# A change to a kernel

A Trainium2 kernel in Tile. Each change is traced through the code before it is run; then its result is given, and at the end why.

## The inputs

From the reference program:

~~~python
D_MODEL = 1024
BATCH = 1
SEQ = 256
DEPTH = 2
N_MIXERS = 2
N_HEADS = 16
HEAD_DIM = 64
ATTN_WIDTH = N_HEADS * HEAD_DIM
NSA_KV_GROUPS = 4
NSA_Q_PER_GROUP = N_HEADS // NSA_KV_GROUPS
CMP_BLOCK = 32
CMP_STRIDE = 16
CMP_HIDDEN = 2 * HEAD_DIM
SLC_BLOCK = 64
SLC_TOPK = 16
WINDOW = 512
FORCE_SCORE = 1.0e4
NSA_IN_COLS = ATTN_WIDTH + 6 * NSA_KV_GROUPS * HEAD_DIM + 3 * N_HEADS
FOX_IN_COLS = 3 * ATTN_WIDTH + N_HEADS
FOX_F_BIAS_INIT = 3.0
Q_BLOCK = 128
ROPE_THETA = 10000.0
PEER_HEADS = 8
PEER_N_KEYS = 128
PEER_N_EXPERTS = PEER_N_KEYS * PEER_N_KEYS
PEER_QUERY_DIM = 256
PEER_TOPK = 16
PEER_TOKEN_CHUNK = 128
RMS_EPS = 1e-6
NEG_INF = -1e30
kernel_name = 'hybrid_nsa_fox_peer'
~~~

The reference program's inputs, by name, type and shape:

~~~text
x: float32 [1, 256, 1024]
l0_attn_norm: float32 [1024]
l0_w_in: float32 [1024, 2608]
l0_cmp_pe_k: float32 [4, 32, 64]
l0_cmp_w1_k: float32 [4, 32, 64, 128]
l0_cmp_w2_k: float32 [4, 128, 64]
l0_cmp_pe_v: float32 [4, 32, 64]
l0_cmp_w1_v: float32 [4, 32, 64, 128]
l0_cmp_w2_v: float32 [4, 128, 64]
l0_w_out: float32 [1024, 1024]
l0_ffn_norm: float32 [1024]
l0_peer_wq: float32 [1024, 2048]
l0_peer_keys: float32 [8, 2, 128, 128]
l0_peer_u: float32 [16384, 1024]
l0_peer_v: float32 [16384, 1024]
l1_attn_norm: float32 [1024]
l1_w_in: float32 [1024, 3088]
l1_f_bias: float32 [16]
l1_w_out: float32 [1024, 1024]
l1_ffn_norm: float32 [1024]
l1_peer_wq: float32 [1024, 2048]
l1_peer_keys: float32 [8, 2, 128, 128]
l1_peer_u: float32 [16384, 1024]
l1_peer_v: float32 [16384, 1024]
final_norm: float32 [1024]
~~~

## The kernel

This version passes the check below. Parts that the changes do not touch are left out, as marked.

~~~python
import numpy as np
from contextlib import ExitStack
import concourse.bass as bass
import concourse.tile as tile
from concourse import mybir
from concourse._compat import with_exitstack
F32 = mybir.dt.float32
F32R = mybir.dt.float32r
F16 = mybir.dt.float16
BF16 = mybir.dt.bfloat16
U32 = mybir.dt.uint32
AF = mybir.ActivationFunctionType
ALU = mybir.AluOpType
AX = mybir.AxisListType
P = 128
S = 256
D = 1024
NB = 128
NEG = -1.0e30
FMIN = -3.0e38
GSC = 32768.0
EPS = 1e-6
RSK = 0.703952253
G0 = 20
NE = 64
LC = 16384
CAND_N = [16, 8, 5, 4, 3, 2, 2, 2]
CAND_START = [0, 16, 24, 29, 33, 36, 38, 40] + list(range(42, 50))
NCAND = 50
NSA_TILES = [(0, 512), (512, 512), (1024, 512), (1536, 512), (2048, 256), (2304, 304)]
FOX_TILES = [(0, 512), (512, 512), (1024, 512), (1536, 512), (2048, 512), (2560, 512)]
@with_exitstack
def body(ctx, tc, A, out):
    nc = tc.nc
    V, ACT, PE, GP, SP = nc.vector, nc.scalar, nc.tensor, nc.gpsimd, nc.sync
    const = ctx.enter_context(tc.tile_pool(name="const", bufs=1))
    arena = const.tile([P, LC], F32, name="arena")
    xh = const.tile([P, 8, S], F32R, name="xh")
    xl = const.tile([P, 8, S], F32R, name="xl")
    ident = const.tile([P, P], F32, name="ident")
    identb = const.tile([P, P], BF16, name="identb")
    maskb = const.tile([P, P], BF16, name="maskb")
    iota = const.tile([P, P, 4], F16, name="iota")
    dram = ctx.enter_context(tc.tile_pool(name="dram", bufs=1, space=bass.MemoryType.DRAM))
    big = ctx.enter_context(tc.tile_pool(name="big", bufs=1))
    ustr = ctx.enter_context(tc.tile_pool(name="ustr", bufs=2))
    vst = ctx.enter_context(tc.tile_pool(name="vst", bufs=2))
    sm = ctx.enter_context(tc.tile_pool(name="sm", bufs=2))
    ps = ctx.enter_context(tc.tile_pool(name="ps", bufs=2, space=bass.MemoryType.PSUM))
    def view(v, shape):
        if len(shape) > 1:
            names = "abcde"[:len(shape)]
            v = v.rearrange("p (" + " ".join(names) + ") -> p " + " ".join(names),
                            **{k: s for k, s in zip(names[1:], shape[1:])})
        return v
    def ar(off, *shape, dt=None):
        v = arena[:, off:off + int(np.prod(shape))]
        return view(v.bitcast(dt) if dt is not None else v, shape)
    cnt = [0]
    def tl(pool, tag, shape, dt=F32, bufs=2):
        cnt[0] += 1
        t = pool.tile([P] + list(shape), dt, tag=tag, bufs=bufs, name=f"{tag}_{cnt[0]}")
        return t
    def pst(tag, bufs=2):
        return tl(ps, tag, [512], bufs=bufs)
    def smt(tag, shape, dt=F32, bufs=2):
        return tl(sm, tag, shape, dt, bufs)
    def t4k(*shape, dt=F32):
        return tl(vst, "vhl", shape, dt, 3)
    def t2k(*shape, dt=F32):
        return tl(vst, "vraw", shape, dt, 3)
    HB = 10240
    h = ar(HB, 2, D)
    h_dram = tl(dram, "hd", [2, D], bufs=1)
    def h_out():
        SP.dma_start(h_dram, h)
    def h_in(src=None):
        SP.dma_start(h, h_dram if src is None else src)
    xsrc = A["x"].rearrange("(t p) d -> p t d", p=P)
    for tt in range(2):
        SP.dma_start(h[:, tt], xsrc[:, tt])
    ACT.dma_start(ident, A["ident"])
    V.tensor_copy(identb, ident)
    GP.iota(iota, pattern=[[1, P], [0, 4]], base=0, channel_multiplier=0, allow_small_or_imprecise_dtypes=True)
    mtmp = t2k(P)
    ACT.dma_start(mtmp, A["cmask"])
    V.tensor_copy(maskb, mtmp)
    def split(raw, hi, lo, eng=None):
        ACT.copy(hi, raw)
        (eng or V).tensor_tensor(lo, raw, hi.bitcast(F32), ALU.subtract)
    def rstd_of(tt, junk):
        ss = smt("ss", [2])
        for nh in range(2):
            ACT.activation(junk[:, nh * 512:nh * 512 + 512], h[:, tt, nh * 512:nh * 512 + 512], AF.Square, accum_out=ss[:, nh:nh + 1])
        w, wk, y0, a, z, e, p = (smt(f"r{i}", [1]) for i in range(7))
        sh = smt("sh", [1], U32)
        V.tensor_scalar(w, ss[:, 0:1], ss[:, 1:2], EPS * D, ALU.add, ALU.add)
        V.tensor_scalar(sh, w.bitcast(U32), 1, None, ALU.logical_shift_right)
        V.tensor_scalar(y0.bitcast(U32), sh, -1.0, float(0x5F1FFFF9), ALU.mult, ALU.add)
        V.tensor_scalar(wk, w, RSK * RSK, None, ALU.mult)
        V.tensor_scalar(a, y0, y0, w, ALU.mult, ALU.mult)
        V.tensor_scalar(z, a, -2.38924456, y0, ALU.add, ALU.mult)
        V.tensor_scalar(e, z, z, wk, ALU.mult, ALU.mult)
        V.tensor_scalar(p, e, 0.375, -1.25, ALU.mult, ALU.add)
        V.tensor_scalar(p, p, e, 1.875, ALU.mult, ALU.add)
        rs = smt("rs", [1])
        V.tensor_scalar(rs, p, z, -RSK * float(D) ** 0.5, ALU.mult, ALU.mult)
        return rs
    def gain_in(gi):
        g = t4k(D)
        SP.dma_start(g, A["gains"][gi:gi + 1, :].broadcast_to((P, D)))
        return g
    def norm_T(tt, gain, y_off):
        y = ar(y_off + tt * D, D)
        rs = rstd_of(tt, y)
        for nh in range(2):
            cs = slice(nh * 512, nh * 512 + 512)
            V.scalar_tensor_tensor(y[:, cs], h[:, tt, cs], rs, gain[:, cs], ALU.mult, ALU.mult)
            pt = pst("h")
            for c in range(4):
                PE.transpose(pt[:, c * P:(c + 1) * P], y[:, (nh * 4 + c) * P:(nh * 4 + c + 1) * P], ident)
            for c in range(0, 4, 2):
                src = pt[:, c * P:(c + 2) * P].rearrange("p (c t) -> p c t", c=2)
                cc = nh * 4 + c
                hi = xh[:, cc:cc + 2, tt * P:(tt + 1) * P]
                ACT.copy(hi, src)
                V.tensor_tensor(xl[:, cc:cc + 2, tt * P:(tt + 1) * P], src, hi.bitcast(F32), ALU.subtract)
    ring = [0]
    def w_half(HL, src, n, eng=None):
        i = ring[0] % 3
        ring[0] += 1
        raw = ar(i * 2048, 4, 512)[:, :, :n]
        hi = view(HL[:, i * 4096:i * 4096 + 2048], (4, 512))[:, :, :n]
        lo = view(HL[:, i * 4096 + 2048:i * 4096 + 4096], (4, 512))[:, :, :n]
        SP.dma_start(raw, src)
        for c in range(0, 4, 2):
            split(raw[:, c:c + 2], hi[:, c:c + 2], lo[:, c:c + 2], eng)
        return hi, lo
    def proj_mm(o, n, half, tt, sh, sl, wh, wl):
        tsl = slice(tt * P, (tt + 1) * P)
        for c in range(4):
            cc = half * 4 + c
            PE.matmul(o[:, :n], sh[:, cc, tsl], wh[:, c], start=cc == 0, stop=False)
            PE.matmul(o[:, :n], sh[:, cc, tsl], wl[:, c], start=False, stop=False)
            PE.matmul(o[:, :n], sl[:, cc, tsl], wh[:, c], start=False, stop=cc == 7)
    def proj_tok(HL, src, n, sh, sl, between=None, first=False):
        o = [pst("m", bufs=4), pst("m", bufs=4)]
        halves = [src[:, half * 4:half * 4 + 4, :] for half in range(2)]
        if first:
            ws = [w_half(HL, x, n, GP) for x in halves]
            for tt in range(2):
                for half in range(2):
                    proj_mm(o[tt], n, half, tt, sh, sl, *ws[half])
            return o
        for half in range(2):
            wh, wl = w_half(HL, halves[half], n)
            for tt in range(2):
                proj_mm(o[tt], n, half, tt, sh, sl, wh, wl)
            if between:
                between()
        return o
    def out_proj(HL, w, oh, ol, gi):
        gain = gain_in(gi)
        o = [[pst("m", bufs=4) for _ in range(2)] for _ in range(2)]
        half_in = lambda i: w_half(HL, w[i // 2][:, i % 2 * 4:i % 2 * 4 + 4, :], 512)
        ws = [half_in(0)]
        for tt in range(2):
            proj_mm(o[tt][0], 512, 0, tt, oh, ol, *ws[0])
        ws += [half_in(i) for i in range(1, 4)]
        for tt in range(2):
            for i in range(1, 4):
                proj_mm(o[tt][i // 2], 512, i % 2, tt, oh, ol, *ws[i])
            for nh in range(2):
                hs = h[:, tt, nh * 512:(nh + 1) * 512]
                V.tensor_tensor(hs, o[tt][nh], hs, ALU.add)
            norm_T(tt, gain, 0)
        h_out()
    def nsa():
        HL = tl(big, "E", [16384], F32R, 1)
        oh = view(HL[:, 12288:14336], (8, S))
        ol = view(HL[:, 14336:16384], (8, S))
        TOK, XO, SO = 10240, 12288, 14336
        qT = ar(6144, 8, S)
        kT = ar(8192, 2, 2, S)
        vt = ar(9216, 2, 2, 256)
        tok = ar(TOK, 2, 2, 4, P)
        X = ar(XO, 2, 16, 4, 16)
        small = ar(SO, 2048)
        gates = small[:, 0:96].rearrange("p (t c) -> p t c", t=2)
        kcT = small[:, 96:128].rearrange("p (g c) -> p g c", g=2)
        vc = small[:, 128:192]
        pe2 = small[:, 192:320].rearrange("p (k g j) -> p k g j", k=2, g=4)
        mc = small[:, 320:384].rearrange("p (k t c) -> p k t c", k=2, t=2)
        w2 = small[:, 384:896].rearrange("p (k g d) -> p k g d", k=2, g=4)
        hidb = small[:, 1024:1536].rearrange("p (k d) -> p k d", k=4)
        tabs = small[:, 1536:2048].rearrange("p (i t e) -> p i t e", i=4, t=2)
        SP.dma_start(tabs, A["rope"])
        SP.dma_start(pe2, A["pe2"])
        SP.dma_start(mc, A["mcmp"])
        SP.dma_start(w2, A["w2"])
        wsrc = {}
        for off, n in NSA_TILES:
            wsrc[off] = A["w_in0"][:, off * 8:(off + n) * 8].rearrange("p (c n) -> p c n", c=8)
        def rope(src, nh, ti, tt, dst, dup=1):
            s3 = src.rearrange("p (h e) -> p h e", e=64)
            ab = t4k(2, 512)
            a = ab[:, 0, :nh * 64].rearrange("p (h e) -> p h e", e=64)
            b = ab[:, 1, :nh * 64].rearrange("p (h e) -> p h e", e=64)
            cs = tabs[:, 2 * ti, tt, :]
            sn = tabs[:, 2 * ti + 1, tt, :]
            V.tensor_tensor(a, s3, cs.unsqueeze(1).broadcast_to((P, nh, 64)), ALU.mult)
            V.tensor_tensor(b[:, :, :32], s3[:, :, 32:], sn[:, :32].unsqueeze(1).broadcast_to((P, nh, 32)), ALU.mult)
            V.tensor_tensor(b[:, :, 32:], s3[:, :, :32], sn[:, 32:].unsqueeze(1).broadcast_to((P, nh, 32)), ALU.mult)
            if dup == 1:
                V.tensor_tensor(dst, a, b, ALU.add)
            else:
                d4 = dst.rearrange("p h (u e) -> p h u e", u=2)
                for u in range(2):
                    V.tensor_tensor(d4[:, :, u], a, b, ALU.add)
        o = proj_tok(HL, wsrc[0], 512, xh, xl, first=True)
        for tt in range(2):
            rope(o[tt][:, :256], 4, 1, tt, tok[:, tt, 0], dup=2)
            t4 = tok[:, tt, 1].rearrange("p g (u e) -> p g u e", u=2)
            for u in range(2):
                ACT.copy(t4[:, :, u], o[tt][:, 256:512].rearrange("p (g e) -> p g e", e=64))
        o = proj_tok(HL, wsrc[512], 512, xh, xl)
        for tt in range(2):
            kf = t2k(4, P)
            rope(o[tt], 8, 1, tt, kf.rearrange("p b (u e) -> p (b u) e", u=2))
            pt = pst("g")
            for b in range(4):
                PE.transpose(pt[:, b * P:(b + 1) * P], kf[:, b], ident)
            ACT.copy(kT.rearrange("p g b t -> p b g t")[:, :, :, tt * P:(tt + 1) * P],
                     pt.rearrange("p (b g t) -> p b g t", b=2, g=2))
        for kv in range(2):
# ... lines 236 to 287 left out
        def q_tile(qi, off):
            o = proj_tok(HL, wsrc[off], 512, xh, xl, step)
            for tt in range(2):
                qf = t2k(4, P)
                rope(o[tt], 8, 0, tt, qf.rearrange("p b (u e) -> p (b u) e", u=2))
                pt = pst("g")
                for b in range(4):
                    PE.transpose(pt[:, b * P:(b + 1) * P], qf[:, b], ident)
                ACT.copy(qT[:, qi * 4:qi * 4 + 4, tt * P:(tt + 1) * P], pt.rearrange("p (b t) -> p b t", b=4))
        q_tile(0, 1024)
        q_tile(1, 1536)
        o = proj_tok(HL, wsrc[2048], 256, xh, xl, step)
        for tt in range(2):
            ACT.copy(vt[:, tt, 0], o[tt][:, :256])
        o = proj_tok(HL, wsrc[2304], 304, xh, xl, step)
        for tt in range(2):
            ACT.copy(vt[:, tt, 1], o[tt][:, :256])
            ACT.activation(gates[:, tt], o[tt][:, 256:304], AF.Sigmoid)
        step()
        pc = ar(XO, 2, 16, 32)
        pcT = ar(XO + 1024, 4, S)
        GP.memset(ar(XO, 1024), 0.0)
        for tt in range(2):
            p3 = pc[:, tt, :, :15]
            for s in range(2):
                sc = pst("h")
                s3 = sc[:, :P].rearrange("p (i c) -> p i c", c=16)
                for j in range(8):
# ... lines 316 to 337 left out
        for j in range(8):
# ... lines 339 to 341 left out
            for qt in range(2):
                K = P * (qt + 1)
# ... lines 344 to 377 left out
            for b in range(2):
                for s in range(2):
                    rows = slice(64 * s, 64 * s + 64)
                    g = g01 + 2 * s
                    gs = slice(64 * g, 64 * g + 64)
                    PE.matmul(po[rows, :S], vt[:, 0, b, gs], PT0[:, s, b, :], start=False, stop=False, tile_position=(0, 64 * s))
                    PE.matmul(po[rows, P:S], vt[:, 1, b, gs], PT1[:, s, b, :], start=False, stop=b == 1, tile_position=(0, 64 * s))
            ACT.copy(oh[:, j], po[:, :S])
            V.tensor_tensor(ol[:, j], po[:, :S], oh[:, j].bitcast(F32), ALU.subtract)
        h_in(xsrc)
        out_proj(HL, A["w_out0"], oh, ol, 1)
    def fox():
        HL = tl(big, "E", [16384], F32R, 1)
        oh = view(HL[:, 12288:14336], (8, S))
        ol = view(HL[:, 14336:16384], (8, S))
        qa = ar(6144, 16, S)
        ka = ar(10240, 16, S)
        vt = ar(14336, 2, D)
        wsrc = [A["w_in1"][:, off * 8:(off + n) * 8].rearrange("p (c n) -> p c n", c=8) for off, n in FOX_TILES]
        for nh in range(2):
            o = proj_tok(HL, wsrc[4 + nh], 512, xh, xl, first=nh == 0)
            for tt in range(2):
                ACT.copy(vt[:, tt, nh * 512:(nh + 1) * 512], o[tt])
        wf = t2k(8, 16)
        wfh = view(HL[:, 12288:12416], (8, 16))
        wfl = view(HL[:, 12416:12544], (8, 16))
        fb = smt("fb", [1], bufs=1)[:16]
        SP.dma_start(wf, A["w_f1"])
        SP.dma_start(fb, A["f_bias"])
        split(wf, wfh, wfl)
        pf = pst("h")
        for c in range(8):
            PE.matmul(pf[:16, :S], wfh[:, c], xh[:, c], start=c == 0, stop=False)
            PE.matmul(pf[:16, :S], wfh[:, c], xl[:, c], start=False, stop=False)
            PE.matmul(pf[:16, :S], wfl[:, c], xh[:, c], start=False, stop=c == 7)
        lf = [t4k(4, S)[:16], t2k(S)[:16]]
        lt = [lf[0][:, i] for i in range(4)] + [lf[1]]
        fx, z, s_, s2, pl = lt
        V.tensor_scalar(fx, pf[:16, :S], fb, None, ALU.add)
        ACT.activation(z, fx, AF.Abs)
        ACT.activation(z, z, AF.Exp, scale=-1.0)
        V.tensor_scalar(s_, z, 2.0, None, ALU.add)
        V.reciprocal(s_, s_)
        V.tensor_tensor(s_, z, s_, ALU.mult)
# ... lines 422 to 437 left out
        for ti in range(4):
            isq = ti < 2
            dst = qa if isq else ka
            o = [pst("m", bufs=4) for _ in range(4)]
            for half in range(2):
                wh, wl = w_half(HL, wsrc[ti][:, half * 4:half * 4 + 4, :], 512)
                for b in range(4):
                    bs = slice(b * P, (b + 1) * P)
                    for c in range(4):
                        cc = half * 4 + c
                        PE.matmul(o[b][:, :S], wh[:, c, bs], xh[:, cc], start=cc == 0, stop=False)
                        PE.matmul(o[b][:, :S], wh[:, c, bs], xl[:, cc], start=False, stop=False)
                        PE.matmul(o[b][:, :S], wl[:, c, bs], xh[:, cc], start=False, stop=cc == 7)
            for b in range(4):
                hd = ((ti % 2) * 4 + b) * 2
                sc = 0.125 if isq else 1.0
                ACT.activation(dst[0:64, hd], o[b][0:64, :S], AF.Copy, scale=sc)
                V.tensor_scalar(dst[0:64, hd + 1], o[b][64:128, :S], sc, None, ALU.mult)
        for j in range(8):
            PTt = t4k(768)
            PT0 = view(PTt[:, :512], (2, S))
            PT1 = view(PTt[:, 512:], (2, P))
            for qt in range(2):
                K = P * (qt + 1)
# ... lines 462 to 483 left out
                if qt:
                    ACT.copy(PT1, pt[:, S:].rearrange("p (s q) -> p s q", s=2))
            po = pst("h")
            for s in range(2):
                rows = slice(64 * s, 64 * s + 64)
                hs = slice(64 * (2 * j + s), 64 * (2 * j + s) + 64)
                PE.matmul(po[rows, :S], vt[:, 0, hs], PT0[:, s, :], start=True, stop=False, tile_position=(0, 64 * s))
                PE.matmul(po[rows, P:S], vt[:, 1, hs], PT1[:, s, :], start=False, stop=True, tile_position=(0, 64 * s))
            ACT.copy(oh[:, j], po[:, :S])
            V.tensor_tensor(ol[:, j], po[:, :S], oh[:, j].bitcast(F32), ALU.subtract)
        h_in()
        out_proj(HL, A["w_out1"], oh, ol, 3)
    def load_split(src, eng=None):
        raw = tl(ustr, "raw", [8, P], bufs=3)
        SP.dma_start(raw, src)
        parts = []
        for hf in range(2):
            hi = tl(ustr, "hi", [4, P], F32R, 4)
            lo = tl(ustr, "lo", [4, P], F32R, 4)
            split(raw[:, 4 * hf:4 * hf + 4], hi, lo, eng)
            parts.append((hi, lo))
        return parts
    def feat_block(parts):
        o = pst("h")
        for c in range(8):
            hi, lo = parts[c // 4]
            PE.matmul(o[:, :S], hi[:, c % 4], xh[:, c], start=c == 0, stop=False)
            PE.matmul(o[:, :S], hi[:, c % 4], xl[:, c], start=False, stop=False)
            PE.matmul(o[:, :S], lo[:, c % 4], xh[:, c], start=False, stop=c == 7)
        return o
    def peer(li):
        wq, keysd, uT, vd = A[f"wq{li}"], A[f"keys{li}"], A[f"u{li}"], A[f"v{li}"]
        T0 = 0
        keys = ar(T0 + 2048, 16, P)
        SP.dma_start(keys, keysd)
        gte = tl(big, "E", [NE, S], F32, 1)
        gtl = ar(0, NB - NE, S)
        off = T0 + 4096
        top = ar(off, 2, 8, 2, 16)
# ... lines 523 to 527 left out
        SB = off
# ... lines 529 to 531 left out
        QT_ = off
        off += 3 * 256
        def scores(b, qT):
            pscore = pst("g")
            for tt in range(2):
                PE.matmul(pscore[:, tt * P:(tt + 1) * P], qT[:, tt * P:(tt + 1) * P], keys[:, b], start=True, stop=True)
            sb = ar(SB + (b % 4) * 256, 2, P)
            ACT.copy(sb, pscore[:, :S].rearrange("p (t k) -> p t k", t=2))
            for tt in range(2):
                s2 = ar(S2 + ((2 * b + tt) % 4) * 128, P)
                V.max(topf[:, tt, b, 0:8], sb[:, tt])
                V.max_index(idx[:, tt, b, 0:8], topf[:, tt, b, 0:8], sb[:, tt])
                V.match_replace(s2, topf[:, tt, b, 0:8], sb[:, tt], FMIN)
                V.max(topf[:, tt, b, 8:16], s2)
                V.max_index(idx[:, tt, b, 8:16], topf[:, tt, b, 8:16], s2)
        last = None
        for b in range(16):
            pq = feat_block(load_split(wq[b], GP))
            if last is not None:
                scores(b - 1, last)
            last = ar(QT_ + (b % 3) * 256, S)
            ACT.copy(last, pq[:, :S])
        scores(15, last)
        st16 = ar(off, 128).bitcast(F16)
        off += 128
        jt16 = ar(off, 128).bitcast(F16)
        off += 128
        SP.dma_start(ar(off, 512), A["jtab"])
        V.tensor_copy(st16, ar(off, 512)[:, :256])
        V.tensor_copy(jt16, ar(off, 512)[:, 256:])
# ... lines 562 to 586 left out
        for tt in range(2):
# ... lines 588 to 632 left out
        def finish(tt):
            pt = pst("g")
            PE.transpose(pt[:, 0:P], i12[:, tt, 0].rearrange("p h k -> p (h k)"), ident)
            PE.transpose(pt[:, P:2 * P], i12[:, tt, 1].rearrange("p h k -> p (h k)"), ident)
            PE.transpose(pt[:, 2 * P:3 * P], gf[:, tt].rearrange("p h k -> p (h k)"), ident)
            ts = slice(tt * P, (tt + 1) * P)
            ACT.copy(hkT[:, 0:3, ts], pt[:, 0:3 * P].rearrange("p (a t) -> p a t", a=3))
            V.tensor_tensor(hkT[:, 3, ts], pt[:, 2 * P:3 * P], hkT[:, 2, ts], ALU.subtract)
        def gate_group(t0, n, lo, hi, tag, bufs, alloc):
            w = hi - lo
            pg = pst(tag, bufs)
# ... lines 644 to 657 left out
        def gates_late(t0):
            pv = gate_group(t0, 8, NE, NB, "m", 4, lambda: t4k(256, 4, dt=F16))
            ACT.activation(gtl[:, :, t0:t0 + 8], pv, AF.Copy, scale=1.0 / GSC)
# ... lines 661 to 667 left out
        acc = [[pst("m", bufs=4) for _ in range(2)] for _ in range(2)]
        def v_gate(g):
            gh = tl(vst, "gh", [S], F32R, 3)
            gl = tl(vst, "gl", [S], F32R, 3)
            split(g, gh, gl)
            return gh, gl
        def v_half(b, nh):
            raw = t2k(512)
            SP.dma_start(raw, vd[b * P:(b + 1) * P, nh * 512:(nh + 1) * 512])
            vhl = t4k(2, 512, dt=F32R)
            split(raw, vhl[:, 0], vhl[:, 1])
            return vhl[:, 0], vhl[:, 1]
        def v_whole(b):
            return load_split(vd[b * P:(b + 1) * P, :].rearrange("p (c n) -> p c n", n=P))
        def v_mm(tt, nh, gg, vv, first=False, last=False):
            ts = slice(tt * P, (tt + 1) * P)
            (gh, gl), (vh, vl) = gg, vv
            PE.matmul(acc[tt][nh], gh[:, ts], vh, start=first, stop=False)
            PE.matmul(acc[tt][nh], gh[:, ts], vl, start=False, stop=False)
            PE.matmul(acc[tt][nh], gl[:, ts], vh, start=False, stop=last)
        for i in range(NB - NE + 1):
# ... lines 689 to 693 left out
            if i > 0:
                gg = v_gate(gtl[:, i - 1])
                for nh in range(2):
                    vv = v_half(NE + i - 1, nh)
                    for tt in range(2):
                        v_mm(tt, nh, gg, vv, first=i == 1)
            if i % 2 == 0 and i < 64:
                t0 = i * 4
                pv = gate_group(t0, 8, 0, NE, "g", 2, lambda: tl(vst, "oh", [256, 4], F16, 2))
                ge = gte[:, :, t0:t0 + 8]
                V.scalar_tensor_tensor(ge, pv, 1.0 / GSC, ge, ALU.mult, ALU.mult)
        h_in()
        gain = gain_in(2) if li == 0 else None
        if li == 1:
            gain = t4k(D)
            SP.dma_start(gain, A["final_norm"].broadcast_to((P, D)))
        for b in range(NE - 3):
            gg = v_gate(gte[:, b])
            vv = v_whole(b)
            for nh in range(2):
                for tt in range(2):
                    v_mm(tt, nh, gg, vv[nh])
        tail = []
        for b in range(NE - 3, NE):
            gg = v_gate(gte[:, b])
            tail.append((gg, v_whole(b) if b > NE - 3 else [v_half(b, nh) for nh in range(2)]))
        for tt in range(2):
            for nh in range(2):
                for i, (gg, vv) in enumerate(tail):
                    v_mm(tt, nh, gg, vv[nh], last=i == 2)
            for nh in range(2):
                hs = h[:, tt, nh * 512:(nh + 1) * 512]
                V.tensor_tensor(hs, acc[tt][nh], hs, ALU.add)
            if li == 0:
                norm_T(tt, gain, 6144)
            else:
                y = ar(6144 + tt * D, D)
                rs = rstd_of(tt, y)
                for nh in range(2):
                    cs = slice(nh * 512, nh * 512 + 512)
                    V.scalar_tensor_tensor(y[:, cs], h[:, tt, cs], rs, gain[:, cs], ALU.mult, ALU.mult)
                    SP.dma_start(out[tt * P:(tt + 1) * P, cs], y[:, cs])
        if li == 0:
            h_out()
    gain0 = gain_in(0)
    for tt in range(2):
        norm_T(tt, gain0, 14336)
    nsa()
    peer(0)
    fox()
    peer(1)
def _half_tiles(w, tiles):
    r = w.reshape(8, P, -1).transpose(1, 0, 2)
    return np.concatenate([r[:, :, o:o + n].reshape(P, 8 * n) for o, n in tiles], axis=1)
def _arrange(inp):
    a = {}
    a["x"] = inp["x"].reshape(S, D)
    a["gains"] = np.stack([inp[k] for k in ("l0_attn_norm", "l0_ffn_norm", "l1_attn_norm", "l1_ffn_norm")])
    a["final_norm"] = inp["final_norm"].reshape(1, D)
    a["ident"] = np.eye(P, dtype=np.float32)
    ii = np.arange(P)
    a["cmask"] = np.where(ii[None, :] <= ii[:, None], 0.0, NEG).astype(np.float32)
    inv = (np.float32(10000.0) ** (-np.arange(32, dtype=np.float32) / np.float32(32))).astype(np.float32)
    ang = (np.arange(S, dtype=np.float32)[:, None] * inv[None, :]).astype(np.float32)
    cs, sn = np.cos(ang).astype(np.float32), np.sin(ang).astype(np.float32)
    cc = np.concatenate([cs, cs], 1)
    sg = np.concatenate([-sn, sn], 1)
    tabs = np.stack([cc * np.float32(0.125), sg * np.float32(0.125), cc, sg])
    a["rope"] = tabs.reshape(4, 2, P, 64).transpose(2, 0, 1, 3)
    hd = np.arange(64)
    kv = lambda i, g: 1024 + (i * 4 + g) * 64 + hd
    pair_heads = [((j // 4 + 2 * s) * 4 + j % 4) for j in range(8) for s in range(2)]
    cols = [kv(0, g) for g in range(4)] + [kv(1, g) for g in range(4)]
    cols += [kv(2, g) for g in (0, 2, 1, 3)] + [kv(4, g) for g in (0, 2, 1, 3)]
    cols += [hh * 64 + hd for hh in pair_heads]
    cols += [kv(3, g) for g in range(4)] + [kv(5, g) for g in range(4)]
    cols += [np.array([1024 + 1536 + b * 16 + g * 4 + r for r in range(4) for g in range(4)]) for b in range(3)]
    cols = np.concatenate(cols)
    a["w_in0"] = _half_tiles(inp["l0_w_in"][:, cols], NSA_TILES)
    rows = np.concatenate([hh * 64 + hd for hh in pair_heads])
    wo = lambda w: w.reshape(8, P, 2, 512).transpose(2, 1, 0, 3)
    a["w_out0"] = wo(inp["l0_w_out"][rows])
    a["w_out1"] = wo(inp["l1_w_out"])
    pk = lambda p: p.reshape(4, 16, 2, 64).transpose(2, 3, 0, 1).reshape(P, 4, 16)
    a["pe2"] = np.stack([pk(inp["l0_cmp_pe_k"]), pk(inp["l0_cmp_pe_v"])], 1)
    w1 = lambda w: w.reshape(4, 16, 2, 64, P).transpose(2, 3, 1, 0, 4).reshape(P, 16, 4, P)
    a["w1"] = np.stack([w1(inp["l0_cmp_w1_k"]), w1(inp["l0_cmp_w1_v"])])
    a["w2"] = np.stack([inp["l0_cmp_w2_k"].transpose(1, 0, 2), inp["l0_cmp_w2_v"].transpose(1, 0, 2)], 1)
    t = np.arange(S).reshape(2, P)
    c = np.arange(16)
    ok = (16 * c[None, None, :] + 31 <= t[:, :, None]).transpose(1, 0, 2)
    a["mcmp"] = np.stack([np.where(ok, 0.0, NEG), ok], 1).astype(np.float32)
    a["w_in1"] = _half_tiles(inp["l1_w_in"][:, :3072], FOX_TILES)
    a["w_f1"] = inp["l1_w_in"][:, 3072:].reshape(8, P, 16).transpose(1, 0, 2)
    a["f_bias"] = inp["l1_f_bias"].reshape(16, 1)
    j = np.repeat(np.arange(16), 16)
    a["jtab"] = np.broadcast_to(np.concatenate([np.array(CAND_START)[j], j]).astype(np.float32), (P, 512))
    for li in range(2):
        p = f"l{li}_peer_"
        a[f"wq{li}"] = inp[p + "wq"].reshape(8, P, 16, P).transpose(2, 1, 0, 3)
        a[f"keys{li}"] = inp[p + "keys"].reshape(16, P, P).transpose(2, 0, 1)
        a[f"u{li}"] = inp[p + "u"].reshape(NB, P, 8, P).transpose(0, 3, 2, 1)
        a[f"v{li}"] = inp[p + "v"]
    return {k: np.ascontiguousarray(np.asarray(x)) for k, x in a.items()}
def kernel(**inputs):
    import concourse.bacc as _bacc
    from concourse.bass_utils import run_bass_kernel_spmd as _run
    arrays = _arrange({k: np.asarray(x) for k, x in inputs.items()})
    nc = _bacc.Bacc("TRN2", target_bir_lowering=False, num_devices=1)
    A = {k: nc.dram_tensor(f"in_{k}", x.shape, mybir.dt.from_np(x.dtype), kind="ExternalInput").ap()
         for k, x in arrays.items()}
    out = nc.dram_tensor("out_0_dram", (S, D), F32, kind="ExternalOutput").ap()
    with tile.TileContext(nc) as tc:
        body(tc, A, out)
    r = _run(nc, [{f"in_{k}": x for k, x in arrays.items()}], core_ids=[0])
    return r.results[0]["out_0_dram"].reshape(1, S, D)
~~~

## The check

Each version is built for the chip and then run in the instruction-level simulator with its race detector on. The run must end, and the outputs must be finite and agree with the reference within bounds. A version can fail by a data race, a semaphore race, a deadlock, NaN or inf, wrong values, a read of memory that it has not written, or a refusal by the build. The simulator fills memory that was never written with NaN and refuses most reads of bytes that still belong to an earlier tile. Tile gives a tile its slot at its first write; tiles of one tag take their slots in the order in which the code first writes them, while other ready work may be reordered; a deadlock over slots is found when the kernel is built.

## Change 1, to the kernel above

~~~diff
--- before.py
+++ after.py
@@ -77,21 +77,23 @@
     def h_in(src=None):
         SP.dma_start(h, h_dram if src is None else src)
     xsrc = A["x"].rearrange("(t p) d -> p t d", p=P)
-    for tt in range(2):
-        SP.dma_start(h[:, tt], xsrc[:, tt])
-    ACT.dma_start(ident, A["ident"])
-    V.tensor_copy(identb, ident)
-    GP.iota(iota, pattern=[[1, P], [0, 4]], base=0, channel_multiplier=0, allow_small_or_imprecise_dtypes=True)
-    mtmp = t2k(P)
-    ACT.dma_start(mtmp, A["cmask"])
-    V.tensor_copy(maskb, mtmp)
+    gcols = const.tile([P, 4, 8], F32, name="gcols")
+    SP.dma_start(ident, A["ident"])
+    for nh in range(2):
+        SP.dma_start(h[:, 0, nh * 512:(nh + 1) * 512], xsrc[:, 0, nh * 512:(nh + 1) * 512])
+    ACT.dma_start(gcols, A["gains"])
+    def late_consts():
+        V.tensor_copy(identb, ident)
+        GP.iota(iota, pattern=[[1, P], [0, 4]], base=0, channel_multiplier=0, allow_small_or_imprecise_dtypes=True)
+        mtmp = t2k(P)
+        SP.dma_start(mtmp, A["cmask"])
+        V.tensor_copy(maskb, mtmp)
     def split(raw, hi, lo, eng=None):
         ACT.copy(hi, raw)
         (eng or V).tensor_tensor(lo, raw, hi.bitcast(F32), ALU.subtract)
-    def rstd_of(tt, junk):
-        ss = smt("ss", [2])
-        for nh in range(2):
-            ACT.activation(junk[:, nh * 512:nh * 512 + 512], h[:, tt, nh * 512:nh * 512 + 512], AF.Square, accum_out=ss[:, nh:nh + 1])
+    def squares(ss, tt, nh, junk):
+        ACT.activation(ar(junk + nh * 512, 512), h[:, tt, nh * 512:nh * 512 + 512], AF.Square, accum_out=ss[:, nh:nh + 1])
+    def rstd_of(ss, tt):
         w, wk, y0, a, z, e, p = (smt(f"r{i}", [1]) for i in range(7))
         sh = smt("sh", [1], U32)
         V.tensor_scalar(w, ss[:, 0:1], ss[:, 1:2], EPS * D, ALU.add, ALU.add)
@@ -103,36 +105,53 @@
         V.tensor_scalar(e, z, z, wk, ALU.mult, ALU.mult)
         V.tensor_scalar(p, e, 0.375, -1.25, ALU.mult, ALU.add)
         V.tensor_scalar(p, p, e, 1.875, ALU.mult, ALU.add)
-        rs = smt("rs", [1])
+        rs = smt(f"rs{tt}", [1])
         V.tensor_scalar(rs, p, z, -RSK * float(D) ** 0.5, ALU.mult, ALU.mult)
         return rs
-    def gain_in(gi):
-        g = t4k(D)
-        SP.dma_start(g, A["gains"][gi:gi + 1, :].broadcast_to((P, D)))
-        return g
-    def norm_T(tt, gain, y_off):
-        y = ar(y_off + tt * D, D)
-        rs = rstd_of(tt, y)
-        for nh in range(2):
-            cs = slice(nh * 512, nh * 512 + 512)
-            V.scalar_tensor_tensor(y[:, cs], h[:, tt, cs], rs, gain[:, cs], ALU.mult, ALU.mult)
-            pt = pst("h")
+    class Norm:
+        def __init__(self, gi, hi, lo, junk):
+            self.gi, self.hi, self.lo, self.junk = gi, hi, lo, junk
+            self.ss, self.rs = [smt("ss", [2]) for _ in range(2)], []
+        def piece(self, tt, nh):
+            pt = pst("g")
             for c in range(4):
-                PE.transpose(pt[:, c * P:(c + 1) * P], y[:, (nh * 4 + c) * P:(nh * 4 + c + 1) * P], ident)
-            for c in range(0, 4, 2):
-                src = pt[:, c * P:(c + 2) * P].rearrange("p (c t) -> p c t", c=2)
                 cc = nh * 4 + c
-                hi = xh[:, cc:cc + 2, tt * P:(tt + 1) * P]
-                ACT.copy(hi, src)
-                V.tensor_tensor(xl[:, cc:cc + 2, tt * P:(tt + 1) * P], src, hi.bitcast(F32), ALU.subtract)
+                o = pt[:, c * P:(c + 1) * P]
+                PE.transpose(o, h[:, tt, cc * P:(cc + 1) * P], ident)
+            for c in range(4):
+                cc = nh * 4 + c
+                o = pt[:, c * P:(c + 1) * P]
+                g = gcols[:, self.gi, cc:cc + 1]
+                hi, lo = (x[:, cc, tt * P:(tt + 1) * P] for x in (self.hi, self.lo))
+                ACT.activation(hi, o, AF.Copy, scale=g)
+                V.scalar_tensor_tensor(lo, o, g, hi.bitcast(F32), ALU.mult, ALU.subtract)
+            squares(self.ss[tt], tt, nh, self.junk)
+            if nh == 1:
+                self.rs.append(rstd_of(self.ss[tt], tt))
+        def scaled(self, hi, lo):
+            for tt in range(2):
+                ts = slice(tt * P, (tt + 1) * P)
+                pt = pst("g")
+                PE.transpose(pt[:, :P], self.rs[tt].broadcast_to((P, P)), ident)
+                row = t2k(P)
+                ACT.copy(row, pt[:, :P])
+                z = t4k(8, P)
+                for q in range(2):
+                    cs = slice(4 * q, 4 * q + 4)
+                    V.tensor_tensor(z[:, cs], self.hi[:, cs, ts].bitcast(F32), self.lo[:, cs, ts].bitcast(F32), ALU.add)
+                    V.tensor_tensor(z[:, cs], z[:, cs], row.unsqueeze(1).broadcast_to((P, 4, P)), ALU.mult)
+                    ACT.copy(hi[:, cs, ts], z[:, cs])
+                    V.tensor_tensor(lo[:, cs, ts], z[:, cs], hi[:, cs, ts].bitcast(F32), ALU.subtract)
     ring = [0]
-    def w_half(HL, src, n, eng=None):
+    def w_half(HL, src, n, eng=None, pieces=1):
         i = ring[0] % 3
         ring[0] += 1
         raw = ar(i * 2048, 4, 512)[:, :, :n]
         hi = view(HL[:, i * 4096:i * 4096 + 2048], (4, 512))[:, :, :n]
         lo = view(HL[:, i * 4096 + 2048:i * 4096 + 4096], (4, 512))[:, :, :n]
-        SP.dma_start(raw, src)
+        for i in range(pieces):
+            cs = slice(i * 4 // pieces, (i + 1) * 4 // pieces)
+            SP.dma_start(raw[:, cs], src[:, cs])
         for c in range(0, 4, 2):
             split(raw[:, c:c + 2], hi[:, c:c + 2], lo[:, c:c + 2], eng)
         return hi, lo
@@ -143,14 +162,16 @@
             PE.matmul(o[:, :n], sh[:, cc, tsl], wh[:, c], start=cc == 0, stop=False)
             PE.matmul(o[:, :n], sh[:, cc, tsl], wl[:, c], start=False, stop=False)
             PE.matmul(o[:, :n], sl[:, cc, tsl], wh[:, c], start=False, stop=cc == 7)
-    def proj_tok(HL, src, n, sh, sl, between=None, first=False):
+    def proj_tok(HL, src, n, sh, sl, between=None, ws=None, steps=()):
         o = [pst("m", bufs=4), pst("m", bufs=4)]
         halves = [src[:, half * 4:half * 4 + 4, :] for half in range(2)]
-        if first:
-            ws = [w_half(HL, x, n, GP) for x in halves]
+        if ws:
+            steps = list(steps)
             for tt in range(2):
                 for half in range(2):
                     proj_mm(o[tt], n, half, tt, sh, sl, *ws[half])
+                    if steps:
+                        steps.pop(0)()
             return o
         for half in range(2):
             wh, wl = w_half(HL, halves[half], n)
@@ -160,21 +181,32 @@
                 between()
         return o
     def out_proj(HL, w, oh, ol, gi):
-        gain = gain_in(gi)
         o = [[pst("m", bufs=4) for _ in range(2)] for _ in range(2)]
         half_in = lambda i: w_half(HL, w[i // 2][:, i % 2 * 4:i % 2 * 4 + 4, :], 512)
         ws = [half_in(0)]
         for tt in range(2):
             proj_mm(o[tt][0], 512, 0, tt, oh, ol, *ws[0])
         ws += [half_in(i) for i in range(1, 4)]
-        for tt in range(2):
-            for i in range(1, 4):
-                proj_mm(o[tt][i // 2], 512, i % 2, tt, oh, ol, *ws[i])
-            for nh in range(2):
-                hs = h[:, tt, nh * 512:(nh + 1) * 512]
-                V.tensor_tensor(hs, o[tt][nh], hs, ALU.add)
-            norm_T(tt, gain, 0)
-        h_out()
+        norm = Norm(gi, oh, ol, 12288)
+        mm = lambda tt, i: proj_mm(o[tt][i // 2], 512, i % 2, tt, oh, ol, *ws[i])
+        def add(tt, nh):
+            for q in range(2):
+                hs = slice(nh * 512 + q * 256, nh * 512 + q * 256 + 256)
+                V.tensor_tensor(h[:, tt, hs], o[tt][nh][:, q * 256:q * 256 + 256], h[:, tt, hs], ALU.add)
+        mm(0, 1)
+        add(0, 0)
+        mm(0, 2)
+        mm(0, 3)
+        add(0, 1)
+        mm(1, 1)
+        add(1, 0)
+        norm.piece(0, 0)
+        mm(1, 2)
+        norm.piece(0, 1)
+        mm(1, 3)
+        norm.piece(1, 0)
+        add(1, 1)
+        return norm
     def nsa():
         HL = tl(big, "E", [16384], F32R, 1)
         oh = view(HL[:, 12288:14336], (8, S))
@@ -194,10 +226,6 @@
         w2 = small[:, 384:896].rearrange("p (k g d) -> p k g d", k=2, g=4)
         hidb = small[:, 1024:1536].rearrange("p (k d) -> p k d", k=4)
         tabs = small[:, 1536:2048].rearrange("p (i t e) -> p i t e", i=4, t=2)
-        SP.dma_start(tabs, A["rope"])
-        SP.dma_start(pe2, A["pe2"])
-        SP.dma_start(mc, A["mcmp"])
-        SP.dma_start(w2, A["w2"])
         wsrc = {}
         for off, n in NSA_TILES:
             wsrc[off] = A["w_in0"][:, off * 8:(off + n) * 8].rearrange("p (c n) -> p c n", c=8)
@@ -217,12 +245,24 @@
                 d4 = dst.rearrange("p h (u e) -> p h u e", u=2)
                 for u in range(2):
                     V.tensor_tensor(d4[:, :, u], a, b, ALU.add)
-        o = proj_tok(HL, wsrc[0], 512, xh, xl, first=True)
+        norm = Norm(0, xh, xl, 12288)
+        norm.piece(0, 0)
+        norm.piece(0, 1)
+        ws = [w_half(HL, wsrc[0][:, :4], 512, pieces=2)]
+        SP.dma_start(h[:, 1], xsrc[:, 1])
+        ws.append(w_half(HL, wsrc[0][:, 4:], 512, GP))
+        SP.dma_start(tabs, A["rope"])
+        SP.dma_start(pe2, A["pe2"])
+        o = proj_tok(HL, wsrc[0], 512, xh, xl, ws=ws, steps=[lambda: norm.piece(1, 0), lambda: norm.piece(1, 1)])
+        SP.dma_start(mc, A["mcmp"])
+        SP.dma_start(w2, A["w2"])
+        late_consts()
         for tt in range(2):
+            V.tensor_scalar(tabs[:, :, tt], tabs[:, :, tt], norm.rs[tt], None, ALU.mult)
             rope(o[tt][:, :256], 4, 1, tt, tok[:, tt, 0], dup=2)
             t4 = tok[:, tt, 1].rearrange("p g (u e) -> p g u e", u=2)
             for u in range(2):
-                ACT.copy(t4[:, :, u], o[tt][:, 256:512].rearrange("p (g e) -> p g e", e=64))
+                ACT.activation(t4[:, :, u], o[tt][:, 256:512].rearrange("p (g e) -> p g e", e=64), AF.Copy, scale=norm.rs[tt])
         o = proj_tok(HL, wsrc[512], 512, xh, xl)
         for tt in range(2):
             kf = t2k(4, P)
@@ -298,11 +338,11 @@
         q_tile(1, 1536)
         o = proj_tok(HL, wsrc[2048], 256, xh, xl, step)
         for tt in range(2):
-            ACT.copy(vt[:, tt, 0], o[tt][:, :256])
+            ACT.activation(vt[:, tt, 0], o[tt][:, :256], AF.Copy, scale=norm.rs[tt])
         o = proj_tok(HL, wsrc[2304], 304, xh, xl, step)
         for tt in range(2):
-            ACT.copy(vt[:, tt, 1], o[tt][:, :256])
-            ACT.activation(gates[:, tt], o[tt][:, 256:304], AF.Sigmoid)
+            ACT.activation(vt[:, tt, 1], o[tt][:, :256], AF.Copy, scale=norm.rs[tt])
+            ACT.activation(gates[:, tt], o[tt][:, 256:304], AF.Sigmoid, scale=norm.rs[tt])
         step()
         pc = ar(XO, 2, 16, 32)
         pcT = ar(XO + 1024, 4, S)
@@ -385,8 +425,8 @@
             ACT.copy(oh[:, j], po[:, :S])
             V.tensor_tensor(ol[:, j], po[:, :S], oh[:, j].bitcast(F32), ALU.subtract)
         h_in(xsrc)
-        out_proj(HL, A["w_out0"], oh, ol, 1)
-    def fox():
+        return out_proj(HL, A["w_out0"], oh, ol, 1)
+    def fox(norm):
         HL = tl(big, "E", [16384], F32R, 1)
         oh = view(HL[:, 12288:14336], (8, S))
         ol = view(HL[:, 14336:16384], (8, S))
@@ -394,22 +434,27 @@
         ka = ar(10240, 16, S)
         vt = ar(14336, 2, D)
         wsrc = [A["w_in1"][:, off * 8:(off + n) * 8].rearrange("p (c n) -> p c n", c=8) for off, n in FOX_TILES]
+        ws = [w_half(HL, wsrc[4][:, i * 4:i * 4 + 4], 512, GP) for i in range(2)]
         for nh in range(2):
-            o = proj_tok(HL, wsrc[4 + nh], 512, xh, xl, first=nh == 0)
+            steps = [lambda: norm.piece(1, 0), lambda: norm.piece(1, 1)]
+            o = proj_tok(HL, wsrc[4 + nh], 512, xh, xl, ws=None if nh else ws, steps=steps)
+            if nh == 0:
+                norm.scaled(oh, ol)
+                h_out()
             for tt in range(2):
-                ACT.copy(vt[:, tt, nh * 512:(nh + 1) * 512], o[tt])
+                ACT.activation(vt[:, tt, nh * 512:(nh + 1) * 512], o[tt], AF.Copy, scale=norm.rs[tt])
         wf = t2k(8, 16)
-        wfh = view(HL[:, 12288:12416], (8, 16))
-        wfl = view(HL[:, 12416:12544], (8, 16))
+        wfh = tl(vst, "gh", [S], F32R, 3)[:, :128].rearrange("p (c n) -> p c n", c=8)
+        wfl = tl(vst, "gl", [S], F32R, 3)[:, :128].rearrange("p (c n) -> p c n", c=8)
         fb = smt("fb", [1], bufs=1)[:16]
         SP.dma_start(wf, A["w_f1"])
         SP.dma_start(fb, A["f_bias"])
         split(wf, wfh, wfl)
         pf = pst("h")
         for c in range(8):
-            PE.matmul(pf[:16, :S], wfh[:, c], xh[:, c], start=c == 0, stop=False)
-            PE.matmul(pf[:16, :S], wfh[:, c], xl[:, c], start=False, stop=False)
-            PE.matmul(pf[:16, :S], wfl[:, c], xh[:, c], start=False, stop=c == 7)
+            PE.matmul(pf[:16, :S], wfh[:, c], oh[:, c], start=c == 0, stop=False)
+            PE.matmul(pf[:16, :S], wfh[:, c], ol[:, c], start=False, stop=False)
+            PE.matmul(pf[:16, :S], wfl[:, c], oh[:, c], start=False, stop=c == 7)
         lf = [t4k(4, S)[:16], t2k(S)[:16]]
         lt = [lf[0][:, i] for i in range(4)] + [lf[1]]
         fx, z, s_, s2, pl = lt
@@ -445,9 +490,9 @@
                     bs = slice(b * P, (b + 1) * P)
                     for c in range(4):
                         cc = half * 4 + c
-                        PE.matmul(o[b][:, :S], wh[:, c, bs], xh[:, cc], start=cc == 0, stop=False)
-                        PE.matmul(o[b][:, :S], wh[:, c, bs], xl[:, cc], start=False, stop=False)
-                        PE.matmul(o[b][:, :S], wl[:, c, bs], xh[:, cc], start=False, stop=cc == 7)
+                        PE.matmul(o[b][:, :S], wh[:, c, bs], oh[:, cc], start=cc == 0, stop=False)
+                        PE.matmul(o[b][:, :S], wh[:, c, bs], ol[:, cc], start=False, stop=False)
+                        PE.matmul(o[b][:, :S], wl[:, c, bs], oh[:, cc], start=False, stop=cc == 7)
             for b in range(4):
                 hd = ((ti % 2) * 4 + b) * 2
                 sc = 0.125 if isq else 1.0
@@ -492,7 +537,7 @@
             ACT.copy(oh[:, j], po[:, :S])
             V.tensor_tensor(ol[:, j], po[:, :S], oh[:, j].bitcast(F32), ALU.subtract)
         h_in()
-        out_proj(HL, A["w_out1"], oh, ol, 3)
+        return out_proj(HL, A["w_out1"], oh, ol, 3)
     def load_split(src, eng=None):
         raw = tl(ustr, "raw", [8, P], bufs=3)
         SP.dma_start(raw, src)
@@ -503,20 +548,19 @@
             split(raw[:, 4 * hf:4 * hf + 4], hi, lo, eng)
             parts.append((hi, lo))
         return parts
-    def feat_block(parts):
-        o = pst("h")
-        for c in range(8):
+    def feat_block(parts, sh=xh, sl=xl, o=None, cs=range(8)):
+        o = pst("h") if o is None else o
+        for c in cs:
             hi, lo = parts[c // 4]
-            PE.matmul(o[:, :S], hi[:, c % 4], xh[:, c], start=c == 0, stop=False)
-            PE.matmul(o[:, :S], hi[:, c % 4], xl[:, c], start=False, stop=False)
-            PE.matmul(o[:, :S], lo[:, c % 4], xh[:, c], start=False, stop=c == 7)
+            PE.matmul(o[:, :S], hi[:, c % 4], sh[:, c], start=c == 0, stop=False)
+            PE.matmul(o[:, :S], hi[:, c % 4], sl[:, c], start=False, stop=False)
+            PE.matmul(o[:, :S], lo[:, c % 4], sh[:, c], start=False, stop=c == 7)
         return o
-    def peer(li):
+    def peer(li, norm):
         wq, keysd, uT, vd = A[f"wq{li}"], A[f"keys{li}"], A[f"u{li}"], A[f"v{li}"]
         T0 = 0
         keys = ar(T0 + 2048, 16, P)
         SP.dma_start(keys, keysd)
-        gte = tl(big, "E", [NE, S], F32, 1)
         gtl = ar(0, NB - NE, S)
         off = T0 + 4096
         top = ar(off, 2, 8, 2, 16)
@@ -536,22 +580,33 @@
             for tt in range(2):
                 PE.matmul(pscore[:, tt * P:(tt + 1) * P], qT[:, tt * P:(tt + 1) * P], keys[:, b], start=True, stop=True)
             sb = ar(SB + (b % 4) * 256, 2, P)
-            ACT.copy(sb, pscore[:, :S].rearrange("p (t k) -> p t k", t=2))
             for tt in range(2):
+                ACT.activation(sb[:, tt], pscore[:, tt * P:(tt + 1) * P], AF.Copy, scale=norm.rs[tt])
                 s2 = ar(S2 + ((2 * b + tt) % 4) * 128, P)
                 V.max(topf[:, tt, b, 0:8], sb[:, tt])
                 V.max_index(idx[:, tt, b, 0:8], topf[:, tt, b, 0:8], sb[:, tt])
                 V.match_replace(s2, topf[:, tt, b, 0:8], sb[:, tt], FMIN)
                 V.max(topf[:, tt, b, 8:16], s2)
                 V.max_index(idx[:, tt, b, 8:16], topf[:, tt, b, 8:16], s2)
+        sh, sl = norm.hi, norm.lo
+        parts = [load_split(wq[b], GP) for b in range(2)]
+        lead = [feat_block(parts[b], sh, sl, None, range(4)) for b in range(2)]
+        norm.piece(1, 1)
         last = None
         for b in range(16):
-            pq = feat_block(load_split(wq[b], GP))
+            if b < 2:
+                pq = feat_block(parts[b], sh, sl, lead[b], range(4, 8))
+            else:
+                pq = feat_block(load_split(wq[b], GP), sh, sl)
+            if b == 2:
+                norm.scaled(xh, xl)
+                h_out()
             if last is not None:
                 scores(b - 1, last)
             last = ar(QT_ + (b % 3) * 256, S)
             ACT.copy(last, pq[:, :S])
         scores(15, last)
+        gte = tl(big, "E", [NE, S], F32, 1)
         st16 = ar(off, 128).bitcast(F16)
         off += 128
         jt16 = ar(off, 128).bitcast(F16)
@@ -703,7 +758,6 @@
                 ge = gte[:, :, t0:t0 + 8]
                 V.scalar_tensor_tensor(ge, pv, 1.0 / GSC, ge, ALU.mult, ALU.mult)
         h_in()
-        gain = gain_in(2) if li == 0 else None
         if li == 1:
             gain = t4k(D)
             SP.dma_start(gain, A["final_norm"].broadcast_to((P, D)))
@@ -717,38 +771,44 @@
         for b in range(NE - 3, NE):
             gg = v_gate(gte[:, b])
             tail.append((gg, v_whole(b) if b > NE - 3 else [v_half(b, nh) for nh in range(2)]))
+        def fin(tt, nh):
+            for i, (gg, vv) in enumerate(tail):
+                v_mm(tt, nh, gg, vv[nh], last=i == 2)
+            for q in range(2):
+                hs = slice(nh * 512 + q * 256, nh * 512 + q * 256 + 256)
+                V.tensor_tensor(h[:, tt, hs], acc[tt][nh][:, q * 256:q * 256 + 256], h[:, tt, hs], ALU.add)
+        if li == 0:
+            nxt = Norm(2, xh, xl, 6144)
+            fin(0, 0)
+            fin(0, 1)
+            fin(1, 0)
+            nxt.piece(0, 0)
+            fin(1, 1)
+            nxt.piece(0, 1)
+            return nxt
         for tt in range(2):
+            ss = smt("ss", [2])
+            y = ar(8192 + tt * D, D)
             for nh in range(2):
-                for i, (gg, vv) in enumerate(tail):
-                    v_mm(tt, nh, gg, vv[nh], last=i == 2)
+                fin(tt, nh)
+                squares(ss, tt, nh, 6144)
+                cs = slice(nh * 512, nh * 512 + 512)
+                V.tensor_tensor(y[:, cs], h[:, tt, cs], gain[:, cs], ALU.mult)
+            rs = rstd_of(ss, tt)
+            ACT.activation(y[:, :512], y[:, :512], AF.Copy, scale=rs)
+            V.tensor_scalar(y[:, 512:], y[:, 512:], rs, None, ALU.mult)
             for nh in range(2):
-                hs = h[:, tt, nh * 512:(nh + 1) * 512]
-                V.tensor_tensor(hs, acc[tt][nh], hs, ALU.add)
-            if li == 0:
-                norm_T(tt, gain, 6144)
-            else:
-                y = ar(6144 + tt * D, D)
-                rs = rstd_of(tt, y)
-                for nh in range(2):
-                    cs = slice(nh * 512, nh * 512 + 512)
-                    V.scalar_tensor_tensor(y[:, cs], h[:, tt, cs], rs, gain[:, cs], ALU.mult, ALU.mult)
-                    SP.dma_start(out[tt * P:(tt + 1) * P, cs], y[:, cs])
-        if li == 0:
-            h_out()
-    gain0 = gain_in(0)
-    for tt in range(2):
-        norm_T(tt, gain0, 14336)
-    nsa()
-    peer(0)
-    fox()
-    peer(1)
+                cs = slice(nh * 512, nh * 512 + 512)
+                (ACT, SP)[nh].dma_start(out[tt * P:(tt + 1) * P, cs], y[:, cs])
+    norm = peer(0, nsa())
+    peer(1, fox(norm))
 def _half_tiles(w, tiles):
     r = w.reshape(8, P, -1).transpose(1, 0, 2)
     return np.concatenate([r[:, :, o:o + n].reshape(P, 8 * n) for o, n in tiles], axis=1)
 def _arrange(inp):
     a = {}
     a["x"] = inp["x"].reshape(S, D)
-    a["gains"] = np.stack([inp[k] for k in ("l0_attn_norm", "l0_ffn_norm", "l1_attn_norm", "l1_ffn_norm")])
+    a["gains"] = np.stack([inp[k].reshape(8, P).T for k in ("l0_attn_norm", "l0_ffn_norm", "l1_attn_norm", "l1_ffn_norm")], 1)
     a["final_norm"] = inp["final_norm"].reshape(1, D)
     a["ident"] = np.eye(P, dtype=np.float32)
     ii = np.arange(P)
~~~

### Trace

1. Hunks in order.
 - Setup: `gcols` [P,4,8] in `const`; h tile 0 loaded in two halves; `late_consts` delays `identb`, `iota`, `maskb`.
 - `squares` and `rstd_of(ss, tt)`: junk in the arena, tags `rs0`/`rs1`.
 - `Norm`: raw transposes into tag "g", gain as a [P,1] scalar, `rs` deferred; `scaled` rebuilds normalised hi/lo.
 - `w_half`: `pieces`. `proj_tok`: `ws`, `steps`.
 - `out_proj`: new order, writes `oh`/`ol`, returns the norm.
 - nsa: tables, values and gates take `norm.rs`.
 - fox: values scaled, q/k/f read `oh`/`ol`, f weights in tags "gh"/"gl".
 - `feat_block`, peer: lead half-blocks, `gte` moved down, scaled scores, new end.
 - Host: `gains` becomes [P,4,8].

2. Gain layout. `reshape(8, P).T` gives [p,c] = gain[128c+p]. Stacking on axis 1 gives [P,4,8], equal to `gcols`. After the transpose of `h[:, tt, cc*P:...]`, partition p holds feature 128cc+p, so `gcols[:, gi, cc:cc+1]` is the right scalar.

3. `piece` operands. ScalarE reads PSUM and writes SBUF. The VectorE instruction has one PSUM tensor (`o`), one SBUF tensor (`hi`) and a pointer scalar; the Trainium skill's PSUM page limits only a second PSUM tensor input, and pointer scalars do not count. It gives lo = o*g − hi. An activation may take a per-partition scale, as the ScalarE page states.

4. Is `rs` applied everywhere in nsa? Every q and k goes through `rope`, linear in `tabs`; `tabs[:, :, tt]` is multiplied once per tt, before the first `rope` of that tt. Both tables (cos and sin, q and k) lie in the four entries. The v half of tok, both `vt` groups and the sigmoid use `scale=norm.rs[tt]`. Tokens are on partitions in all of these. Lines 236 to 287 are left out; the printed input to them, `tok`, is normalised.

5. First norm, region by region. h is arena 10240..12288, junk 12288..13312, raw ring slots 0..6144, `tabs` 15872..16384: disjoint. `tok` shares 10240 with h, but its first write follows `proj_tok`, whose steps held pieces (1,0) and (1,1). In that call the steps run after tt=0 half 0 and tt=0 half 1; tt=1 matmuls come afterwards and read columns 128:256 that both pieces wrote. `rs` is appended in order tt=0, tt=1. The list is complete before `tabs` is scaled.

6. Late constants. `mtmp` is written by DMA before the copy; `identb` and `maskb` are written in program order before the attention code. `ident` is loaded before the first transpose. In `w_half` the loop reuses `i`, but raw, hi and lo are already formed; pieces=2 gives 0:2 and 2:4, all four chunks.

7. `out_proj` overwrites its own stationary operand, `oh`. Does a matmul still need it? mm with half 0 for both tt is issued first. Then mm(0,1), mm(0,2), mm(0,3) finish tt=0 before `piece(0,0)`, which writes columns 0:128 only. mm(1,2) and mm(1,3) read columns 128:256. `piece(1,0)` follows mm(1,3). The write-after-read waits come from Tile. Ring slots: the fourth `half_in` reuses the first's slot only after both its users were issued. add(0,0) follows the stop of `o[0][0]`, add(0,1) that of `o[0][1]`; likewise tt=1. h is therefore complete for each piece.

8. peer start. Piece (1,1) is outstanding, and writes chunks 4..7, columns 128:256. The leads use `range(4)`, whose chunks are all written. b=0 and b=1 resume with `range(4, 8)`; start at c=0, stop at c=7, each in its own bank, with piece and scores in tag "g". PSUM is h 2 + m 4 + g 2 = 8 banks. The third "h" bank is needed at b=2, after `ACT.copy(last, ...)` of b=0. Tags "hi" and "lo" have 4 slots, exactly the two leads' four; b=2 asks after block 0's last matmul. raw needs two of three. No cycle.

9. Could `gte` take slot "E" under `norm.hi`? `gte` is now created after block 15, the last reader of `sh`, and `scaled` runs at b=2. The slot is free when its first write comes.

10. h in peer is saved only at b==2. Earlier arena writes are keys 2048..4096, `last` slots, and `scores(0)` into top, idx, sb and s2. Printed sizes from 4096 are 512 for top, 1024 for SB, 768 for QT; S2 needs 512. Reaching 10240 would need over 3000 words from lines 523 to 531, which are partly left out. `gtl`, which spans the arena, comes later. The junk write at 12800 precedes these uses. This closes on the printed sizes as far as they go.

11. Scores: `pscore` has tokens on partitions, so scaling by `norm.rs[tt]` recovers the normalised scores. The u phase is nonlinear and uses the default `xh`/`xl`, filled by `scaled`.

12. `scaled`: the broadcast input has in[p,j]=rs[p]; transposed, every partition holds rs[t] along the row. `row` is 128 words, z is 1024 words, the size of "vhl". z=(hi+lo)*row, then split. The source and target differ: oh→xh in peer, xh→oh in fox. Is a zero-step transpose operand legal? Its partition step remains one row and only the free step is zero, so the rule that partitions come from dim 0 holds. The Trainium skill names no bar to a zero free step.

13. End of peer(0) to fox. fin(0,0), fin(0,1) complete h tile 0 before pieces (0,*). fin(1,1) completes tile 1 before return. `xh` has no u-phase readers left. Fox runs pieces (1,0), (1,1) inside the tt=0 matmuls, reading columns 0:128 while writing 128:256. nh=1 has ws=None and still reads the unscaled `xh`, with `scale=norm.rs`: consistent. q, k and f read scaled `oh`; the f weights no longer lie at HL 12288, which would have hit `oh`. `h_out` is issued before `ka` covers h; `h_in` later reloads it. In the gh/gl tags, the tail's three holders end with fin, before fox asks.

14. Small tags. ss has two slots, first written by (0,0) and (1,0), in creation order. rs0 and rs1 have two slots each; the nsa pair is dead when the third norm writes, and the peer(0) pair when the fourth does.

15. Final output: y tt=0 8192..9216, tt=1 9216..10240, junk 6144..7168, h 10240 up. y = h*gain, then rs on both halves, then two DMAs. Every output column is written.

16. Space grows by 128 bytes for `gcols` and one pair of tiny slots; the total cannot be formed with `gate_group` left out.

17. No printed line yields a fault. The riskiest access is `piece` writing `oh` inside `out_proj`; the order mm(1,3) before `norm.piece(1,0)` closes it. What remains is the builder's view of the broadcast transpose and the unseen arena lines. The forecast is a pass.

Verdict before the run: it passes the check (chance of passing: 86 in 100).

### Result

The version passed the check.

## Why change 1 passed

A near version read memory that it had not written, or went out of bounds:

~~~text
RuntimeError: Attempt to read data for sbuf tensor ss_209_1610 (id: 111) accessed memory that's potentially conflicting with
  - ss_4_90 (line 62, id: 16)
~~~

From that version to this one:

~~~diff
--- before.py
+++ after.py
@@ -205,4 +205,5 @@
         norm.piece(0, 1)
         mm(1, 3)
+        norm.piece(1, 0)
         add(1, 1)
         return norm
~~~

The easiest place to break is the half-finished `Norm` that `out_proj` hands to `peer`. `rstd_of` adds `ss[:, 0:1]` and `ss[:, 1:2]`, and `squares` writes one column per piece. For token tile 1, `out_proj` must write column 0 through `norm.piece(1, 0)`; `peer` runs only `norm.piece(1, 1)`, which writes column 1 and calls `rstd_of` at once.

The near version lacks that one line. Counting `tl` calls, `hd` takes 1, `HL` 2 and the first norm's sums 3 and 4, so `ss_4` is token tile 1 of the first norm. With two `ss` slots, `ss_209` is likely tile 1 of the `out_proj` norm. Its column 0 was never written, so those bytes still belonged to `ss_4`. The message reports exactly that read.

The same line writes columns 128:256 of chunks 0 to 3 of `oh` and `ol`. Without it the two lead blocks, `range(4)`, would read attention output there instead of the gained activations (not run past the message).

Its position also holds: `add(1, 0)` has completed that half of h, and `mm(1, 2)`, the last projection reader of those columns in chunks 0 to 3, is issued before it (`mm(1, 3)` reads chunks 4 to 7). The rule that, for most reads, each byte read must be written under its own tile comes from the check and the message.

On a chip. No chip run of this version is shown, and a pass in the simulator leaves that open.

The trace in hindsight. The forecast was right. Step 8 decided it: the leads use chunks "all written" while only piece (1,1) is outstanding, which holds because of `norm.piece(1, 0)`. Step 14 gives the `ss` order, first writes by (0,0) and (1,0), and step 7 the order against the matmuls. Step 14 stops short of saying that `rstd_of` needs both columns, which is the read that the near version failed on. 

The result settles, for the build and simulator, the broadcast transpose of step 12, the arena sizes of step 10 that rested on left-out lines, and the space total of step 16. Step 4 rested in part on the left-out compress lines.

To carry over. When a reduction is split into pieces that one function begins and another finishes, list the pieces run on each side for every tile, and check that every partial-sum column and operand chunk is written before the finishing call or first matmul reads it.
